# Splitting the PSUM-to-SBUF copy of the transposed attention probabilities between the Scalar and Vector engines in the late steps of the mixing pipeline

A Trainium2 kernel in raw Bass, reviewed for correctness before it was run.

## The reference

~~~python
import jax, jax.numpy as jnp
from jax import lax
import numpy as np
D_MODEL = 1024
BATCH = 1
SEQ = 2048
DEPTH = 2
CHUNK = 64
D_MIX = D_MODEL
HEAD_DIM = 64
ATT_WIDTH = D_MIX // 2
ATT_HEADS = ATT_WIDTH // HEAD_DIM
ATT_KV_HEADS = ATT_HEADS // 4
ATT_GROUP = ATT_HEADS // ATT_KV_HEADS
KV_WIDTH = ATT_KV_HEADS * HEAD_DIM
WINDOW = 128
WINDOW_CHUNKS = WINDOW // CHUNK
POOL_WIDTH = D_MIX // 4
POOL_WINDOWS = (2, 4, 8, 16)
POOL_GROUPS = len(POOL_WINDOWS)
POOL_GROUP_DIM = POOL_WIDTH // POOL_GROUPS
RET_WIDTH = D_MIX // 4
RET_HEADS = RET_WIDTH // HEAD_DIM
ROPE_BASE = 10000.0
IN_SIZES = (ATT_WIDTH, KV_WIDTH, KV_WIDTH, POOL_WIDTH, RET_WIDTH, RET_WIDTH, RET_WIDTH, RET_WIDTH)
D_IN = sum(IN_SIZES)
IN_SPLITS = [int(s) for s in np.cumsum(IN_SIZES)[:-1]]
N_EXPERTS = 32
N_EXPERT_GROUPS = 8
EXPERTS_PER_GROUP = N_EXPERTS // N_EXPERT_GROUPS
TOP_K = 2
D_EXPERT = D_MODEL // 2
EPS = 1e-6
kernel_name = "hybrid_swa_pool_retention_grouped_moe"
def rms_norm(x, g=None):
    xf = x.astype(jnp.float32)
    y = xf * lax.rsqrt(jnp.mean(xf * xf, axis=-1, keepdims=True) + EPS)
    if g is not None:
        y = y * g.astype(jnp.float32)
    return y.astype(x.dtype)
def rope(x, pos):
    half = x.shape[-1] // 2
    freq = 1.0 / (ROPE_BASE ** (jnp.arange(half, dtype=jnp.float32) / half))
    ang = pos[:, None] * freq[None, :]
    cos = jnp.cos(ang)[None, :, None, :]
    sin = jnp.sin(ang)[None, :, None, :]
    x1, x2 = x[..., :half], x[..., half:]
    return jnp.concatenate([x1 * cos - x2 * sin, x1 * sin + x2 * cos], axis=-1)
def _chunk_context(t):
    nc = t.shape[1]
    parts = []
    for j in range(WINDOW_CHUNKS - 1, -1, -1):
        if j == 0:
            parts.append(t)
        else:
            pad = [(0, 0), (j, 0)] + [(0, 0)] * (t.ndim - 2)
            parts.append(jnp.pad(t, pad)[:, :nc])
    return jnp.concatenate(parts, axis=2)
def sliding_window_sink_attention(q, k, v, q_gain, k_gain, sinks):
    b, s, _ = q.shape
    nc = s // CHUNK
    q = rms_norm(q.reshape(b, s, ATT_HEADS, HEAD_DIM), q_gain)
    k = rms_norm(k.reshape(b, s, ATT_KV_HEADS, HEAD_DIM), k_gain)
    v = v.reshape(b, s, ATT_KV_HEADS, HEAD_DIM)
    qb = q.reshape(b, nc, CHUNK, ATT_KV_HEADS, ATT_GROUP, HEAD_DIM)
    kb = _chunk_context(k.reshape(b, nc, CHUNK, ATT_KV_HEADS, HEAD_DIM))
    vb = _chunk_context(v.reshape(b, nc, CHUNK, ATT_KV_HEADS, HEAD_DIM))
    sc = jnp.einsum('bnqhgd,bnkhd->bnhgqk', qb, kb).astype(jnp.float32) * (HEAD_DIM ** -0.5)
    key_shift = WINDOW_CHUNKS - 1 - jnp.arange(WINDOW_CHUNKS * CHUNK) // CHUNK
    valid = jnp.arange(nc)[:, None] >= key_shift[None, :]
    sc = jnp.where(valid[None, :, None, None, None, :], sc, jnp.finfo(jnp.float32).min)
    sink = jnp.broadcast_to(sinks.astype(jnp.float32).reshape(1, 1, ATT_KV_HEADS, ATT_GROUP, 1, 1),
                            sc.shape[:-1] + (1,))
    p = jax.nn.softmax(jnp.concatenate([sc, sink], axis=-1), axis=-1)[..., :-1]
    o = jnp.einsum('bnhgqk,bnkhd->bnqhgd', p.astype(vb.dtype), vb)
    return o.reshape(b, s, ATT_WIDTH)
def multiscale_pool(u, pool_w, pool_scale):
    b, s, _ = u.shape
    uf = u.astype(jnp.float32)
    cs = jnp.cumsum(uf, axis=1)
    t1 = jnp.arange(1, s + 1, dtype=jnp.float32)[None, :, None]
    outs = []
    for gi, w in enumerate(POOL_WINDOWS):
        sl = slice(gi * POOL_GROUP_DIM, (gi + 1) * POOL_GROUP_DIM)
        c = cs[..., sl]
        shifted = jnp.pad(c, ((0, 0), (w, 0), (0, 0)))[:, :s]
        mean = (c - shifted) / jnp.minimum(t1, float(w))
        outs.append(mean - uf[..., sl])
    d = jnp.stack(outs, axis=2)
    y = jnp.einsum('bsgc,gce->bsge', d, pool_w.astype(jnp.float32)).reshape(b, s, POOL_WIDTH)
    return (y * pool_scale.astype(jnp.float32)).astype(u.dtype)
def retention(q, k, v, g, pos):
    b, s, _ = q.shape
    nc = s // CHUNK
    q = rope(q.astype(jnp.float32).reshape(b, s, RET_HEADS, HEAD_DIM), pos)
    k = rope(k.astype(jnp.float32).reshape(b, s, RET_HEADS, HEAD_DIM), pos) * (HEAD_DIM ** -0.5)
    v = v.astype(jnp.float32).reshape(b, s, RET_HEADS, HEAD_DIM)
    gamma = 1.0 - jnp.power(2.0, -5.0 - jnp.arange(RET_HEADS, dtype=jnp.float32))
    idx = jnp.arange(CHUNK, dtype=jnp.float32)
    diff = idx[:, None] - idx[None, :]
    dmask = jnp.where(diff >= 0, gamma[:, None, None] ** jnp.maximum(diff, 0.0), 0.0)
    qc = q.reshape(b, nc, CHUNK, RET_HEADS, HEAD_DIM)
    kc = k.reshape(b, nc, CHUNK, RET_HEADS, HEAD_DIM)
    vc = v.reshape(b, nc, CHUNK, RET_HEADS, HEAD_DIM)
    inner = jnp.einsum('bnqhd,bnkhd->bnhqk', qc, kc) * dmask
    inner = jnp.einsum('bnhqk,bnkhe->bnqhe', inner, vc)
    zeta = gamma[:, None] ** (CHUNK - 1.0 - idx)[None, :]
    xi = gamma[:, None] ** (idx + 1.0)[None, :]
    kv = jnp.einsum('bnkhd,hk,bnkhe->bnhde', kc, zeta, vc)
    decay = (gamma ** CHUNK)[None, :, None, None]
    def step(state, kv_n):
        return decay * state + kv_n, state
    _, r_prev = lax.scan(step, jnp.zeros((b, RET_HEADS, HEAD_DIM, HEAD_DIM), jnp.float32),
                         jnp.moveaxis(kv, 1, 0))
    r_prev = jnp.moveaxis(r_prev, 0, 1)
    cross = jnp.einsum('bnqhd,hq,bnhde->bnqhe', qc, xi, r_prev)
    y = rms_norm(inner + cross).reshape(b, s, RET_WIDTH)
    return (jax.nn.silu(g.astype(jnp.float32)) * y).astype(g.dtype)
def moe_ffn(h, router_w, router_b, w_gate, w_up, w_down):
    b, s, d = h.shape
    t = b * s
    hf = h.reshape(t, d)
    scores = jax.nn.sigmoid(jnp.dot(hf.astype(jnp.float32), router_w.astype(jnp.float32)))
    biased = (scores + router_b.astype(jnp.float32)).reshape(t, N_EXPERT_GROUPS, EXPERTS_PER_GROUP)
    group_score = lax.top_k(biased, 2)[0].sum(-1)
    _, g_idx = lax.top_k(group_score, 1)
    in_group = jnp.take_along_axis(biased, g_idx[:, :, None], axis=1)[:, 0]
    _, local = lax.top_k(in_group, TOP_K)
    e_idx = g_idx * EXPERTS_PER_GROUP + local
    gate_w = jnp.take_along_axis(scores, e_idx, axis=1)
    gate_w = gate_w / jnp.sum(gate_w, axis=-1, keepdims=True)
    flat_e = e_idx.reshape(-1)
    order = jnp.argsort(flat_e)
    tok = order // TOP_K
    sizes = jnp.bincount(flat_e, length=N_EXPERTS).astype(jnp.int32)
    xs = hf[tok]
    a = lax.ragged_dot(xs, w_gate, sizes)
    u = lax.ragged_dot(xs, w_up, sizes)
    ys = lax.ragged_dot(jax.nn.silu(a) * u, w_down, sizes)
    y = jnp.zeros_like(ys).at[order].set(ys).reshape(t, TOP_K, d)
    out = jnp.einsum('tkd,tk->td', y, gate_w.astype(y.dtype))
    return out.reshape(b, s, d)
def setup_inputs(seed: int = 0) -> dict:
    key = jax.random.key(seed)
    ks = jax.random.split(key, 16)
    f32 = jnp.float32
    n = lambda k, shape, sc: jax.random.normal(k, shape, f32) * sc
    return {
        "x": n(ks[0], (BATCH, SEQ, D_MODEL), 1.0),
        "norm_mix": 1.0 + n(ks[1], (DEPTH, D_MODEL), 0.1),
        "w_in": n(ks[2], (DEPTH, D_MODEL, D_IN), D_MODEL ** -0.5),
        "q_norm": 1.0 + n(ks[3], (DEPTH, HEAD_DIM), 0.1),
        "k_norm": 1.0 + n(ks[4], (DEPTH, HEAD_DIM), 0.1),
        "sinks": n(ks[5], (DEPTH, ATT_HEADS), 0.5),
        "pool_w": n(ks[6], (DEPTH, POOL_GROUPS, POOL_GROUP_DIM, POOL_GROUP_DIM), POOL_GROUP_DIM ** -0.5),
        "pool_scale": 1.0 + n(ks[7], (DEPTH, POOL_WIDTH), 0.1),
        "w_out": n(ks[8], (DEPTH, D_MIX, D_MODEL), 0.5 * D_MIX ** -0.5),
        "norm_ffn": 1.0 + n(ks[9], (DEPTH, D_MODEL), 0.1),
        "router_w": n(ks[10], (D_MODEL, N_EXPERTS), D_MODEL ** -0.5),
        "router_b": n(ks[11], (N_EXPERTS,), 0.01),
        "w_gate": n(ks[12], (DEPTH, N_EXPERTS, D_MODEL, D_EXPERT), D_MODEL ** -0.5),
        "w_up": n(ks[13], (DEPTH, N_EXPERTS, D_MODEL, D_EXPERT), D_MODEL ** -0.5),
        "w_down": n(ks[14], (DEPTH, N_EXPERTS, D_EXPERT, D_MODEL), 0.5 * D_EXPERT ** -0.5),
    }
def reference(x, norm_mix, w_in, q_norm, k_norm, sinks, pool_w, pool_scale, w_out,
              norm_ffn, router_w, router_b, w_gate, w_up, w_down):
    pos = jnp.arange(x.shape[1], dtype=jnp.float32)
    for l in range(DEPTH):
        h = rms_norm(x, norm_mix[l])
        proj = jnp.einsum('bsd,de->bse', h, w_in[l])
        q_a, k_a, v_a, u_b, q_c, k_c, v_c, g_c = jnp.split(proj, IN_SPLITS, axis=-1)
        y_a = sliding_window_sink_attention(q_a, k_a, v_a, q_norm[l], k_norm[l], sinks[l])
        y_b = multiscale_pool(u_b, pool_w[l], pool_scale[l])
        y_c = retention(q_c, k_c, v_c, g_c, pos)
        mix = jnp.concatenate([y_a, y_b, y_c], axis=-1)
        x = x + jnp.einsum('bse,ed->bsd', mix, w_out[l])
        x = x + moe_ffn(rms_norm(x, norm_ffn[l]), router_w, router_b, w_gate[l], w_up[l], w_down[l])
    return x
_drawn_inputs = setup_inputs
def setup_inputs(seed=0):
    import zlib
    import numpy as np
    out = dict(_drawn_inputs(seed))
    spreads = {}
    factors = {'sinks': 6.636}
    for name, (base, spread) in spreads.items():
        noise = np.random.default_rng([zlib.crc32(name.encode()), seed]).standard_normal(out[name].shape)
        drawn = base * np.exp(spread * noise) if base else spread * noise
        out[name] = __import__('jax').numpy.asarray(drawn.astype(out[name].dtype))
    for name, factor in factors.items():
        out[name] = (out[name] * factor).astype(out[name].dtype)
    return out
~~~

## The kernel before

This version passed the check below.

Parts that the change does not touch are left out, as marked.

~~~python
from contextlib import ExitStack
import numpy as np
import concourse.bass as bass
from concourse import mybir
P = 128
SEQ, D, DEPTH = 2048, 1024, 2
TILES = SEQ // P
DC = D // P
DIN = 2048
HD = 64
QW, KVW, UW, RW = 512, 128, 256, 256
Q0, K0, V0 = 0, QW, QW + KVW
U0 = V0 + KVW
RQ0 = U0 + UW
RV0, RG0 = RQ0 + 2 * RW, RQ0 + 3 * RW
NE, DE = 32, 512
FC = DE // P
NT = 168
WIDTHS = (P,) + (NT,) * 3 + (155,) * 3 + (150,) * 3 + (145,) + (140,) * 3 + (135,) * 3 + (130,) + (P,) * 14
GROUPS = tuple(-(-w // 32) for w in WIDTHS)
BY_ROWS = tuple(w == P for w in WIDTHS)
PARTS = tuple(2 if r else g for r, g in zip(BY_ROWS, GROUPS))
ADDS = tuple((2 if i == len(GROUPS) - 1 else 1) if r else g for i, (r, g) in enumerate(zip(BY_ROWS, GROUPS)))
TURN_PARTS, TURN_ADDS, TURN_ROWS = sum(PARTS), sum(ADDS), sum(BY_ROWS)
GATHERS = (0,) + GROUPS[1:]
LANE_GATHERS = tuple(sum(GATHERS[b::2]) for b in range(2))
GMAX = max(GROUPS)
PIECE = D // 4
ROUNDS = -(-SEQ // NT)
STRIDE = ROUNDS * NT
PADS = 512
PAD_STORES = 2 * (PADS // P) + 2
EPS = 1e-6
BIG = 1e30
FIRST = 4096
ARENA = 25792
WINDOWS = (2, 4, 8, 16)
WHOLE = 3
FACTORED = range(2, 14)
LATE = TILES - 2
PRODS = 4 * WHOLE + 7 * len(FACTORED) + 4
ACT_OUTS = 4 * WHOLE + 4 * len(FACTORED) + 4
DVE_OUTS = 3 * len(FACTORED)
SLOTS = 4
FACTORED_BLOCKS = 7 * len(FACTORED)
BLOCKS = FACTORED_BLOCKS + 8
# ... lines 47 to 49 left out
ALU = mybir.AluOpType
ACT = mybir.ActivationFunctionType
X = mybir.AxisListType.X
CONSTS = {}
# ... lines 54 to 60 left out
NCONST = _at
def constant_arrays():
# ... lines 63 to 80 left out
    put("rev8", np.tile(8 - np.arange(8), (P, 1)))
    put("slot0", np.tile(STRIDE * np.arange(NE), (P, 1)))
    put("thr", np.tile(np.arange(ROUNDS), (P, 1)))
    put("keys", np.tile(32 - np.arange(32), (P, 1)))
    put("first", np.full((P, 32), FIRST * 32))
    put("place32", np.tile(np.arange(32), (P, 1)))
    put("per_width", np.tile(1.0 / np.array(WIDTHS), (P, 1)))
    put("offset", np.tile((1.015 + FIRST * (np.arange(32) == 0)) / np.array(WIDTHS), (P, 1)))
    put("token", i)
    put("ahead", np.tile((np.arange(4)[None, :] < np.arange(4)[:, None]).reshape(1, 16), (P, 1)))
    put("quarter", np.tile(i // 32, (1, GMAX)))
# ... lines 92 to 123 left out
def program(nc, x, small, w_in, w_out, w_gate, w_up, w_down, consts_d, rot_d, pads_d, out):
    hrows = nc.dram_tensor("hrows", (SEQ + PADS, D), F32).ap()
    table = nc.dram_tensor("table", (NE * STRIDE, 2), I32).ap()
    wt = nc.dram_tensor("wt", (8 * P, 2048), F32).ap()
    hpieces, opieces = (t.rearrange("t (a c) -> (t a) c", a=4) for t in (hrows, out))
    ohalves = out.rearrange("t (k c) -> (t k) c", k=2)
    with ExitStack() as ctx:
        def sb(name, cols, dt=F32):
            return ctx.enter_context(nc.sbuf_tensor(name, [P, cols], dt))
        def sem(name):
            return ctx.enter_context(nc.semaphore(name))
        bank = [ctx.enter_context(nc.psum_tensor(f"bank{i}", [P, 512], F32)) for i in range(8)]
        bA, bB, bC, bD, bE, bF, bIP0, bIP1 = bank
        bIP = [bIP0, bIP1]
        cst = sb("cst", NCONST)
# ... lines 139 to 206 left out
        pr = part("mix", 1024).rearrange("p (a g n) -> p a g n", a=2, g=4)
        prT = part("mix", 1024).rearrange("p (a g n) -> p a g n", a=2, g=4)
        made[0] = arena[:, probs_at:probs_at + 2048]
        v0w = [part("mix", 128) for _ in range(2)]
        dT = [part("mix", 256).rearrange("p (j n) -> p j n", j=2) for _ in range(2)]
        raw_uT, uT, sums, sums2 = (part("mix", 2 * (P + n)).rearrange("p (j n) -> p j n", j=2) for n in (0, 16, 16, 16))
        logits4 = part("mix", P)
        state = [part("mix", 128).rearrange("p (j e) -> p j e", j=2) for _ in range(2)]
        kv = part("mix", 128).rearrange("p (j e) -> p j e", j=2)
        ysq, z = (part("mix", 256).rearrange("p (a j e) -> p a j e", a=2, j=2) for _ in range(2))
        yc = part("mix", 256)
        squares = part("mix", 512).bitcast(mybir.dt.bfloat16)
        mixT_flat = part("mix", D)
        mixT = mixT_flat.rearrange("p (d n) -> p d n", d=DC)
        es, sc, bi, losses = (part("mix", 32) for _ in range(4))
        r32, oh1, oh2, pick, slots, junk = (part("mix", 32) for _ in range(6))
        g2, g2n = part("mix", 16).rearrange("p (g k) -> p g k", g=8), part("mix", 16).rearrange("p (g k) -> p g k", g=8)
        g8 = [part("mix", 8) for _ in range(6)]
        slotf = part("mix", 2)
        first_hot, first_pick, first_at = part("mix", 32), part("mix", 32), part("mix", 2)
        spots = [rt[0].rearrange("p n h d -> p (n h d)")[:, P * k:P * k + P] for k in range(2)]
        by_column = [proj[0][:, D * k:D * k + D] for k in range(2)]
        sloti = [sb(f"sloti{b}", 2, I32) for b in range(2)]
        pay = [sb(f"pay{b}", 4, I32) for b in range(2)]
        xg, ysb = ([part("moe", GMAX * PIECE) for _ in range(2)] for _ in range(2))
        xT_all = [part("moe", DC * 32 * GMAX) for _ in range(2)]
        sgm_all, hTm_all = (part("moe", FC * NT) for _ in range(2))
        rows0 = xg[0][:, 0:D]
        piece = part("moe", NE * GMAX).bitcast(I32).rearrange("p (i g) -> p i g", i=NE)
        consts_full, pad_rows = sem("consts_full"), sem("pad_rows")
        par_full, wout_full = sem("par_full"), sem("wout_full")
        ring_full = [sem(f"ring_full{k}") for k in range(SLOTS)]
        made_ready, made_stored = sem("made_ready"), [sem(f"made_stored{k}") for k in range(3)]
        prod_done, act_out, dve_out = sem("prod_done"), sem("act_out"), sem("dve_out")
        sums_ready, pe_sumsq, row_norm = sem("sums_ready"), sem("pe_sumsq"), sem("row_norm")
        win_full = [sem(f"win_full{n}") for n in range(4)]
        win0_full = [sem(f"win0_full{q}") for q in range(4)]
        xr_full, rt_full = ([sem(f"{n}_full{b}") for b in range(2)] for n in ("xr", "rt"))
        xq_full = sem("xq_full")
        x_stored, h_stored, table_clear = sem("x_stored"), sem("h_stored"), sem("table_clear")
        w_full = [[sem(f"w_full{g}{b}") for b in range(2)] for g in range(3)]
        tab_full = [sem(f"tab_full{j}") for j in range(4)]
        slots_written, added = sem("slots_written"), sem("added")
        gathered = [sem(f"gathered{b}") for b in range(2)]
        order_ready = sem("order_ready")
        early_in, spots_ready, pe_numbers, columns_ready = sem("early_in"), sem("spots_ready"), sem("pe_numbers"), sem("columns_ready")
        tab0_in, rows0_in, chosen_ready, down_half = sem("tab0_in"), sem("rows0_in"), sem("chosen_ready"), sem("down_half")
        pe_rows0, xT_part = sem("pe_rows0"), sem("xT_part")
        sumsq_f, hT_ready = sem("sumsq_f"), sem("hT_ready")
        qk_ready, rope_ready, pe_qkrT = sem("qk_ready"), sem("rope_ready"), sem("pe_qkrT")
        qkT_ready, rT_ready, pe_scores = sem("qkT_ready"), sem("rT_ready"), sem("pe_scores")
        neg_max, exp_done, probs_ready = sem("neg_max"), sem("exp_done"), sem("probs_ready")
        inner_ready, pe_h2T, h2T_ready, pe_router = sem("inner_ready"), sem("pe_h2T"), sem("h2T_ready"), sem("pe_router")
        pe_ykv, kvd_read, ysq_ready, z_ready = sem("pe_ykv"), sem("kvd_read"), sem("ysq_ready"), sem("z_ready")
        tanh_gate, silu_ready, yc_ready = sem("tanh_gate"), sem("silu_ready"), sem("yc_ready")
        pe_pT, pT_ready, maps_ready, pe_fold, fold_ready = sem("pe_pT"), sem("pT_ready"), sem("maps_ready"), sem("pe_fold"), sem("fold_ready")
        pe_uT, uT_ready, pool_ready = sem("pe_uT"), sem("uT_ready"), sem("pool_ready")
        pe_ycT, ycT_ready, pe_pv, attn_ready = sem("pe_ycT"), sem("ycT_ready"), sem("pe_pv"), sem("attn_ready")
        vw_ready = sem("vw_ready")
        pe_oproj, x_new = sem("pe_oproj"), sem("x_new")
        hq_full, pe_parts, h2T_half, r2_ready, sumsq_2, h2n_ready = sem("hq_full"), sem("pe_parts"), sem("h2T_half"), sem("r2_ready"), sem("sumsq_2"), sem("h2n_ready")
        parts_read, exp_router, picks_ready, pe_rank = sem("parts_read"), sem("exp_router"), sem("picks_ready"), sem("pe_rank")
        rank_read = sem("rank_read")
        slots_ready = sem("slots_ready")
        passed = sem("passed")
        slots_free = sem("slots_free")
        rounds_ready, keys_ready, pe_order = sem("rounds_ready"), sem("keys_ready"), sem("pe_order")
        gu_done, down_done = sem("gu_done"), sem("down_done")
        x_turned, xT_ready = sem("x_turned"), sem("xT_ready")
        y_turned, y_scaled = sem("y_turned"), sem("y_scaled")
        silu_done, hid_ready = sem("silu_done"), sem("hid_ready")
        x_adds = sem("x_adds")
        block = ctx.enter_context(nc.Block())
        def gu_at(f, k, w):
            n = 2 * f + k
            return (bC, bD, bE)[n // 3][:, (n % 3) * w:(n % 3) * w + w]
        def at_width(tile, w):
            n = tile.shape[1] // NT
            return tile[:, 0:n * w].rearrange("p (n w) -> p n w", w=w)
        def xT_at(b, w):
            return xT_all[b].rearrange("p (n w) -> p n w", n=DC)[:, :, 0:w]
        def windows(tile, at, n, stride, w):
            g = -(-w // 32)
            step = w // g
            first = tile[:, at:at + 32]
            return bass.AP(first.tensor, first.offset, [first.ap[0], [stride, n], [step, g], [1, 32]])
        def tables_to(i):
            return sum(5 if BY_ROWS[k] else 4 for k in range(1, i + 1) if k % 4 == i % 4)
        def lane_gathers_to(i):
            return sum(GATHERS[i % 2:i + 1:2])
        def wait_alone(e, s, value):
# ... lines 298 to 345 left out
        def _(e):
# ... lines 347 to 349 left out
            with e.Fori(0, DEPTH) as l:
# ... lines 351 to 514 left out
                R = read_rounds(e, l)
# ... lines 516 to 545 left out
        def _(e):
# ... lines 547 to 567 left out
            with e.Fori(0, DEPTH) as l:
# ... lines 569 to 641 left out
                R = read_rounds(e, l)
# ... lines 643 to 705 left out
        def _(e):
# ... lines 707 to 711 left out
            with e.Fori(0, DEPTH) as l:
# ... lines 713 to 721 left out
                e.wait_ge(consts_full, 16)
                a(warm[:, :], cst[:, 0:1], ACT.Copy)
                e.drain()
                e.wait_ge(par_full, (l + 1) * 16)
# ... lines 726 to 737 left out
                def whole_columns(t, n):
                    e.wait_ge(prod_done, whole_prod(l, t, n))
                    if t == 0:
                        e.wait_ge(row_norm, l + 1)
                        a(columns(t, n), bIP[n % 2][:, :], ACT.Copy, scale=stat[:, 0:1]).then_inc(act_out, 1)
                    else:
                        a(columns(t, n), bIP[n % 2][:, :], ACT.Copy).then_inc(act_out, 1)
                def partial_columns(s, i):
                    n = 2 * (s % 2)
                    t, u = pair_of(s)
                    e.wait_ge(prod_done, prod_of(l, s, (0, 2, 4, 5)[i]))
                    a((columns(t, n), columns(u, n), columns(u, n + 1), columns(t, n + 1))[i], bIP0[:, :], ACT.Copy).then_inc(act_out, 1)
                def folded(j):
                    e.wait_ge(pe_fold, l * 2 + j + 1)
                    for k in range(2):
                        a(wout[:, 4 + j, 512 * k:512 * k + 512], (bC, bD, bE, bF)[2 * j + k][:, :], ACT.Copy)
                    e.drain().then_inc(fold_ready, 1)
                def step(s, b, front, back, tail):
# ... lines 756 to 774 left out
                    if back:
                        e.wait_ge(pe_qkrT, t0)
                        for g in range(2):
                            a(qT[:, g].rearrange("p c j n -> p j c n"),
                              bC[:, 256 * g:256 * g + 256].rearrange("p (j c n) -> p j c n", j=2, c=2), ACT.Copy, scale=qgs[:, 0:1])
                        a(kTr[:, :, :, o], bD[:, 0:256].rearrange("p (g c n) -> p g c n", g=2, c=2), ACT.Copy,
                          scale=kg).then_inc(qkT_ready, 1)
                        a(rT.rearrange("p j n -> p (j n)"), bE[:, :], ACT.Copy).then_inc(rT_ready, 1)
                        wait_columns(e.wait_ge, l, s - 1, 3)
                        a(eg, rows_of(s - 1)[:, RG0:RG0 + RW], ACT.Tanh, scale=0.5).then_inc(tanh_gate, 1)
# ... lines 785 to 789 left out
                    if back:
                        e.wait_ge(neg_max, t0)
                        for k in range(2):
                            for g in range(4):
                                n = 4 * k + g
                                a(pr[:, k, g], (bC, bD)[k][:, g * P:(g + 1) * P], ACT.Exp, bias=stat[:, 16 + n:17 + n],
                                  scale=1.0, accum_out=stat[:, 24 + n:25 + n])
                        a(stat[:, 40:48], stat[:, 32:40], ACT.Exp).then_inc(exp_done, 1)
# ... lines 798 to 803 left out
                    def router_in():
                        e.wait_ge(pe_parts, t0 - 1)
                        a(logits4, bA[:, 0:P], ACT.Copy).then_inc(parts_read, 1)
                    def router():
                        e.wait_ge(r2_ready, t0 - 1)
                        e.wait_ge(pe_router, t0 - 1)
                        a(es, bA[:, 256:288], ACT.Exp, scale=stat[:, 1:2]).then_inc(exp_router, 1)
                    def sumsq_new(s, o):
                        e.wait_ge(x_new, (l * TILES + s) * 2)
                        at = 62 if s + 1 < LATE else 4
                        a(squares, xr[o], ACT.Square, accum_out=stat[:, at:at + 1]).then_inc(sumsq_2, 1)
                    def h2T_in():
                        e.wait_ge(pe_h2T, l * 2 + s - TILES + 1)
                        a(h2T[:, 4:8], bB[:, :].rearrange("p (d n) -> p d n", d=4), ACT.Copy).then_inc(h2T_half, 1)
                        if s > TILES:
                            a(h2T[:, 0:4], bA[:, :].rearrange("p (d n) -> p d n", d=4), ACT.Copy)
                            e.drain().then_inc(h2T_ready, 1)
                    if tail and not back:
                        h2T_in()
                    if s in FACTORED:
                        partial_columns(s, 2)
                    if tail and s != TILES:
                        router_in()
                    if tail and not back:
                        router()
                        own = xr[1 - TILES % 2]
                        a(by_column[1].rearrange("p (d a i) -> p a d i", a=4, d=DC), own.rearrange("p (a d i) -> p a d i", a=4, d=DC),
                          ACT.Copy, scale=stat[:, 5:6]).then_inc(columns_ready, 1)
                        a(hq, own, ACT.Copy, scale=stat[:, 5:6]).then_inc(h2n_ready, 1)
                    if back:
                        e.wait_ge(pe_ykv, t0)
                        for k in range(2):
                            a(ysq[:, k], (bE, bF)[k][:, 256:384].rearrange("p (h e) -> p h e", h=2), ACT.Square)
                        e.drain().then_inc(ysq_ready, 1)
                    if front:
                        if s > 0:
                            e.wait_ge(pool_ready, t0)
                        e.wait_ge(pe_uT, t0 + 1)
                        for k in range(2):
                            i = a(raw_uT[:, k], bC[:, P * k:P * k + P], ACT.Copy)
                        i.then_inc(uT_ready, 1)
                    if tail and back and s != TILES:
                        router()
                    if s == 1:
                        whole_columns(2, 2)
                    if s in FACTORED:
                        partial_columns(s, 3)
                    if back:
                        e.wait_ge(pe_pT, t0)
                        for k in range(2):
                            a(prT[:, k].rearrange("p g n -> p (g n)"), (bC, bD)[k][:, :], ACT.Copy)
                        e.drain().then_inc(pT_ready, 1)
                        if s == TILES:
                            sumsq_new(TILES - 1, b)
                            h2T_in()
                    if s in (TILES - 2, TILES - 1):
                        whole_columns(TILES - 1, 2 * (s - TILES + 2) + 1)
                    if back:
                        e.wait_ge(pe_pv, t0)
                        a(mixT[:, 0:4].rearrange("p j n -> p (j n)"), bF[:, :], ACT.Copy).then_inc(attn_ready, 1)
                        e.wait_ge(pe_ycT, t0)
                        a(mixT[:, 6:8].rearrange("p j n -> p (j n)"), bE[:, 0:256], ACT.Copy, scale=0.5).then_inc(ycT_ready, 1)
                        if s == 1:
                            whole_columns(2, 3)
                        if s == TILES:
                            router_in()
                            router()
                            e.wait_ge(h2n_ready, t0 - 1)
                            a(by_column[0].rearrange("p (d a i) -> p a d i", a=4, d=DC), h2n.rearrange("p (a d i) -> p a d i", a=4, d=DC),
                              ACT.Copy).then_inc(columns_ready, 1)
                        if s != TILES - 1:
                            sumsq_new(s, o)
                steps(e, step)
                def rows0_in_columns(turn):
                    e.wait_ge(pe_rows0, turn + 1)
                    for d in range(4):
                        a(xT_at(0, P)[:, d], bC[:, d * P:(d + 1) * P], ACT.Copy, scale=gffn8[:, d:d + 1])
                    e.drain().then_inc(xT_part, 1)
                rows0_in_columns(e.snap(turns))
                R = read_rounds(e, l)
                wait_alone(e, h_stored, (l + 1) * TILES * 16)
                wait_alone(e, x_stored, (l + 1) * TILES * 16)
                with e.Fori(0, R) as r:
                    h = e.snap(halves)
                    turn = e.snap(turns)
                    with e.If(r > 0):
                        rows0_in_columns(turn)
                    def y_scale(i, b):
                        if BY_ROWS[i]:
                            weight = tab0[:, 1:2] if i == 0 else tab[:, i, GMAX - 1, 1:2]
                            if i == 0:
                                wait_alone(e, tab0_in, turn * 16 + 16)
                            if i >= 2:
                                e.wait_ge(x_adds, h * 2 + i)
                            for k in range(2):
                                if k == 0:
                                    e.wait_ge(down_half, turn * TURN_ROWS + sum(BY_ROWS[:i + 1]))
                                else:
                                    e.wait_ge(down_done, h * 2 + i + 3)
                                a(ysb[b][:, 512 * k:512 * k + 512], (bF, bIP0)[k][:, :], ACT.Copy,
                                  scale=weight.bitcast(F32)).then_inc(y_scaled, 1)
                            e.drain().then_inc(y_turned, 1)
                            return
                        e.wait_ge(y_turned, h * 2 + i + 2)
                        for g in range(GROUPS[i]):
                            y = ysb[b][:, g * PIECE:(g + 1) * PIECE]
                            a(y, y, ACT.Copy, scale=tab[:, i, g, 1:2].bitcast(F32)).then_inc(y_scaled, 1)
                    def expert(i, half, b, w):
                        n = h * 2 + i
# ... lines 913 to 915 left out
                        e.wait_ge(gu_done, n * 2 + 5)
                        a(sgm[:, 0:2], bC[:, 0:3 * w].rearrange("p (k n) -> p k n", n=w)[:, 0::2], ACT.Silu).then_inc(silu_done, 1)
                        a(sgm[:, 2], gu_at(2, 0, w), ACT.Silu).then_inc(silu_done, 1)
                        e.wait_ge(gu_done, n * 2 + 6)
# ... lines 920 to 925 left out
        def _(e):
# ... lines 927 to 963 left out
            with e.Fori(0, DEPTH) as l:
# ... lines 965 to 1018 left out
                def qk_sums(s):
# ... lines 1020 to 1024 left out
                    e.drain()
                    if s < 2 or s >= LATE:
                        rstd(stat[:, 52:62], (stat[:, 52:62], HD))
                        return
# ... lines 1029 to 1069 left out
                def step(s, b, front, back, tail):
# ... lines 1071 to 1109 left out
                    if back:
                        e.wait_ge(pe_scores, t0)
                        for k in range(2):
                            v.tensor_tensor(iT.rearrange("p (j a) n -> p a j n", a=2)[:, k],
                                            (bE, bF)[k][:, 0:256].rearrange("p (j n) -> p j n", j=2),
                                            bc(causal.unsqueeze(1), [P, 2, P]), ALU.mult)
                        e.drain().then_inc(inner_ready, 1)
                        if isinstance(s, int) and s == 1:
                            for k in range(2):
                                v.memset((bC, bD)[k][:, :].rearrange("p (g c n) -> p g c n", g=2, c=2)[:, :, 0, 64:128], -3e38)
                            e.drain()
                        for k in range(2):
                            v.tensor_reduce(stat[:, 8 + 4 * k:12 + 4 * k], (bC, bD)[k][:, :].rearrange("p (g n) -> p g n", g=4),
                                            X, ALU.max)
                        e.drain()
                        v.tensor_tensor(stat[:, 8:16], stat[:, 8:16], sink, ALU.max)
                        e.drain()
                        v.tensor_scalar(stat[:, 16:24], stat[:, 8:16], -1.0, None, ALU.mult)
                        v.tensor_tensor(stat[:, 32:40], sink, stat[:, 8:16], ALU.subtract)
                        e.drain().then_inc(neg_max, 1)
                    if tail and s != TILES:
                        if back:
                            h2T_in()
                        else:
                            norm_2(TILES)
                            e.wait_ge(pe_numbers, l + 1)
                            spot(0)
                    if s == TILES:
                        add_x(TILES - 1, b, 1)
                    if back:
                        e.wait_ge(tanh_gate, t0)
                        v.scalar_tensor_tensor(out=sg, in0=eg, scalar=1.0, in1=rows_of(s - 1)[:, RG0:RG0 + RW],
                                               op0=ALU.add, op1=ALU.mult).then_inc(silu_ready, 1)
                        e.wait_ge(exp_done, t0)
                        v.tensor_tensor(stat[:, 24:32], stat[:, 24:32], stat[:, 40:48], ALU.add)
                        e.drain()
                        v.reciprocal(stat[:, 24:32], stat[:, 24:32])
                        e.drain()
                        v.tensor_tensor(pr.rearrange("p a g n -> p (a g) n"), pr.rearrange("p a g n -> p (a g) n"),
                                        bc(stat[:, 24:32].unsqueeze(2), [P, 8, P]), ALU.mult).then_inc(probs_ready, 1)
                    if front and back:
                        qk_scaled(s)
                    if back:
                        e.wait_ge(pe_ykv, t0)
                        v.tensor_tensor(kv, bB[:, 0:128].rearrange("p (j e) -> p j e", j=2), state[o], ALU.add)
                        e.drain().then_inc(kvd_read, 1)
                        v.tensor_tensor(state[b], kv, bc(const("gamma").unsqueeze(2), [P, 2, HD]), ALU.mult)
                    if s in FACTORED:
                        finish_columns(s, 1)
                    if back:
                        e.wait_ge(ysq_ready, t0)
                        v.tensor_reduce(stat[:, 48:52], ysq.rearrange("p a j e -> p (a j) e"), X, ALU.add)
                        e.drain()
                        if s + 3 < TILES:
                            e.wait_ge(pe_sumsq, l * (TILES - 1) + s + 3)
                            rstd(zrf, (stat[:, 48:52], HD), (bB[:, 256:260], D))
                        else:
                            rstd(zr, (stat[:, 48:52], HD))
                        for k in range(2):
                            v.tensor_tensor(z[:, k], (bE, bF)[k][:, 256:384].rearrange("p (h e) -> p h e", h=2),
                                            bc(zr[:, 2 * k:2 * k + 2].unsqueeze(2), [P, 2, HD]), ALU.mult)
                        e.drain().then_inc(z_ready, 1)
                    if s == TILES:
                        h2T_in()
                        norm_2(TILES - 1)
                    if tail and s < TILES:
                        route(l, s, b)
                    elif s > TILES:
                        pick_experts(l, s)
                    if s == TILES:
                        pick_experts(l, s)
                    if s in FACTORED:
                        finish_columns(s, 2)
                    if s > 0 and s + 3 < TILES:
                        norm_of(s + 3)
                    if back and tail and s < TILES - 1:
                        place(l, s, b)
                    if s > 0 and s + 3 < TILES:
                        turn_of(s + 3)
                    if back and s < TILES - 1:
                        add_x(s, o, 0)
                        if s == TILES - 2:
                            choose()
                        add_x(s, o, 1)
                        if s % 2 and s < 12:
                            add_blocks(s)
                        if s + 1 >= LATE:
                            norm_2(s)
                    elif s == TILES:
# ... lines 1199 to 1352 left out
                R = read_rounds(e, l)
                wait_alone(e, h_stored, (l + 1) * TILES * 16)
                with e.Fori(0, R) as r:
# ... lines 1356 to 1381 left out
                    def expert(i, half, b, w):
# ... lines 1383 to 1388 left out
                        e.wait_ge(silu_done, n * 3 + 2)
                        v.tensor_tensor(hTm[:, 1:3], sgm[:, 1:3], bD[:, 0:3 * w].rearrange("p (k n) -> p k n", n=w)[:, 0::2],
                                        ALU.mult).then_inc(hid_ready, 1)
                        e.wait_ge(silu_done, n * 3 + 3)
# ... lines 1393 to 1399 left out
        def _(e):
# ... lines 1401 to 1411 left out
            with e.Fori(0, DEPTH) as l:
# ... lines 1413 to 1418 left out
                def step(s, b, front, back, tail):
# ... lines 1420 to 1492 left out
                    def u_turn():
# ... lines 1494 to 1498 left out
                        for k in range(2):
                            i = tr(bC[:, P * k:P * k + P], rows_of(s)[:, U0 + P * k:U0 + P * k + P])
                        i.then_inc(pe_uT, 1)
                    def y_at(a, j):
# ... lines 1503 to 1544 left out
                    if back:
# ... lines 1546 to 1553 left out
                        for j in range(4):
                            tr(bC[:, j * P:(j + 1) * P], qn[:, j * P:(j + 1) * P])
                        for g in range(2):
                            tr(bD[:, g * P:(g + 1) * P], kn[:, g * P:(g + 1) * P])
                        e.wait_ge(rope_ready, t0)
                        for j in range(4):
                            i = tr(bE[:, j * P:(j + 1) * P], rk[:, j * P:(j + 1) * P])
                        i.then_inc(pe_qkrT, 1)
                    def fold(j):
                        e.wait_ge(wout_full, (l + 1) * 16)
                        e.wait_ge(maps_ready, l + 1)
                        for k in range(2):
                            i = mm((bC, bD, bE, bF)[2 * j + k][:, :], pw[:, j], wout[:, 4 + j, 512 * k:512 * k + 512], start=True, stop=True)
                        i.then_inc(pe_fold, 1)
                    if s == 0:
# ... lines 1569 to 1586 left out
                    if back:
                        e.wait_ge(qkT_ready, t0)
                        for g in range(2):
                            for c in range(2):
                                for a in range(2):
                                    ph = slice(64 * a, 64 * a + 64)
                                    q = qT[ph, g, c].rearrange("p j n -> p (j n)")
                                    at = (2 * g + c) * P
                                    dst = (bC, bD)[a]
                                    if c == 0:
                                        f = kTr[ph, g].rearrange("p c r n -> p (c r) n")
# ... lines 1598 to 1621 left out
                    fill(2)
                    fill(3)
                    fill(4)
                    if tail and s != TILES:
                        router_parts()
                    if back and s + 3 < TILES:
                        sumsq(s + 3)
                    if back:
                        rv = rows_of(s - 1)[:, RV0:RV0 + RW]
                        for h in range(4):
                            ph = slice(64 * (h % 2), 64 * (h % 2) + 64)
                            mm(bB[ph, 64 * (h // 2):64 * (h // 2) + 64], rk[:, 256 + 64 * h:320 + 64 * h],
                               rv[:, 64 * h:64 * h + 64], start=True, stop=True)
                        e.wait_ge(inner_ready, t0)
                        for a in range(2):
                            for j in range(2):
                                hh = 2 * j + a
                                i = mm(y_at(a, j), iT[:, hh], rv[:, 64 * hh:64 * hh + 64], start=False, stop=True, skip_group_check=True)
                        i.then_inc(pe_ykv, 1)
                    if front and back:
                        u_turn()
                    if tail and s != TILES:
                        router_fold()
                    if s == TILES:
                        for k in range(2):
                            e.wait_ge(x_new, (t0 - 2) * 2 + k + 1)
                            project(t0, o, k, (0, 2))
                        e.wait_ge(rank_read, t0 - 1)
                        e.wait_ge(kvd_read, t0)
                        h2T_turn(b)
                    fill(5)
                    if back:
                        e.wait_ge(probs_ready, t0)
                        if front:
                            e.wait_ge(uT_ready, t0 + 1)
                        for a in range(2):
                            for g in range(4):
                                i = tr((bC, bD)[a][:, g * P:(g + 1) * P], pr[:, a, g])
                        i.then_inc(pe_pT, 1)
                    fill(6)
                    if back:
                        e.wait_ge(pT_ready, t0)
                        e.wait_ge(vw_ready, t0)
                        e.wait_ge(z_ready, t0)
                        for g in range(2):
                            for c in range(2):
                                for a in range(2):
                                    ph = slice(64 * a, 64 * a + 64)
                                    val = (v0w[o] if c == 0 else rows_of(s - 1)[:, V0:V0 + KVW])[:, 64 * g:64 * g + 64]
                                    dst = bF[ph, :].rearrange("p (j n) -> p j n", j=4)[:, 2 * g:2 * g + 2, 64 * c:64 * c + 64]
                                    i = mm(dst, val, prT[:, a, 2 * g + c], start=True, stop=True)
                        i.then_inc(pe_pv, 1)
                        e.wait_ge(yc_ready, t0)
                        for j in range(2):
                            i = tr(bE[:, j * P:(j + 1) * P], yc[:, j * P:(j + 1) * P])
                        i.then_inc(pe_ycT, 1)
                    fill(7)
                    if back and s < TILES - 1:
                        for k in range(2):
                            if s == 1:
                                e.wait_ge(act_out, whole_out(l, 2, 2 + k))
                            elif s in FACTORED:
                                e.wait_ge(*((dve_out, dve_of(l, s, 2)) if k else (act_out, act_of(l, s, 3))))
                            else:
                                e.wait_ge(act_out, whole_out(l, TILES - 1, k))
                            project(t0, o, k, (0, DC))
                            if k == 0 and tail:
                                rank(t0)
                    elif s == TILES:
                        project(t0, o, 0, (2, 6))
                        router_parts()
                        project(t0, o, 0, (6, DC))
                        router_fold()
                        project(t0, o, 1, (2, DC))
                        rank(t0)
                    elif tail:
                        if not back:
                            rows_turn(e.snap(turns))
                            add_spots(0)
                            idle_products(7)
                            e.wait_ge(rank_read, t0 - 1)
                            rank(t0)
                            idle_products(4)
                            add_spots(1).then_inc(pe_rows0, 1)
                            idle_products(7)
                def rows_turn(turn):
                    wait_alone(e, rows0_in, turn * 16 + 16)
                    for d in range(DC):
                        dst = (bC, bIP1)[d // 4][:, d % 4 * P:d % 4 * P + P]
                        for a in range(4):
                            at = a * PIECE + d * 32
# ... lines 1713 to 1715 left out
                def add_spots(k):
                    e.wait_ge(columns_ready, l * 2 + k + 1)
                    e.wait_ge(spots_ready, l * 2 + k + 1)
                    for d in range(DC):
                        j = mm((bC, bIP1)[d // 4][:, d % 4 * P:d % 4 * P + P], by_column[k][:, d * P:d * P + P], spots[k], start=False, stop=True, skip_group_check=True)
                    return j
                steps(e, step)
# ... lines 1723 to 1774 left out
                R = read_rounds(e, l)
# ... lines 1776 to 1786 left out
_SMALL = ["norm_mix", "norm_ffn", "q_norm", "k_norm", "sinks", "pool_w", "pool_scale", "router_w", "router_b"]
def kernel(**inputs):
# ... lines 1789 to 1798 left out
    args = [nc.dram_tensor(name, a.shape, mybir.dt.from_np(a.dtype), kind="ExternalInput").ap()
            for name, a in arrays.items()]
    out = nc.dram_tensor("out", (SEQ + PADS, D), F32, kind="ExternalOutput").ap()
# ... lines 1802 to 1805 left out
~~~

## The change

In the last three steps that have a back half (`s` = 14, 15, 16) the Scalar engine is on the critical path between the probability transposes and the value products. The change gives one half of that copy, `bD` into `prT[:, 1]`, to the Vector engine, while the Scalar engine still copies `bC` into `prT[:, 0]`. A new semaphore `pT_half` tells the Tensor engine that the Vector half is in place, and the value products wait for both halves. Earlier steps keep both copies on the Scalar engine.

~~~diff
--- before.py
+++ after.py
@@ -251,8 +251,9 @@
         order_ready = sem("order_ready")
         early_in, spots_ready, pe_numbers, columns_ready = sem("early_in"), sem("spots_ready"), sem("pe_numbers"), sem("columns_ready")
         tab0_in, rows0_in, chosen_ready, down_half = sem("tab0_in"), sem("rows0_in"), sem("chosen_ready"), sem("down_half")
         pe_rows0, xT_part = sem("pe_rows0"), sem("xT_part")
+        pT_half = sem("pT_half")
         sumsq_f, hT_ready = sem("sumsq_f"), sem("hT_ready")
         qk_ready, rope_ready, pe_qkrT = sem("qk_ready"), sem("rope_ready"), sem("pe_qkrT")
         qkT_ready, rT_ready, pe_scores = sem("qkT_ready"), sem("rT_ready"), sem("pe_scores")
         neg_max, exp_done, probs_ready = sem("neg_max"), sem("exp_done"), sem("probs_ready")
@@ -849,10 +850,11 @@
                     if s in FACTORED:
                         partial_columns(s, 3)
                     if back:
                         e.wait_ge(pe_pT, t0)
-                        for k in range(2):
-                            a(prT[:, k].rearrange("p g n -> p (g n)"), (bC, bD)[k][:, :], ACT.Copy)
+                        a(prT[:, 0].rearrange("p g n -> p (g n)"), bC[:, :], ACT.Copy)
+                        if s < LATE:
+                            a(prT[:, 1].rearrange("p g n -> p (g n)"), bD[:, :], ACT.Copy)
                         e.drain().then_inc(pT_ready, 1)
                         if s == TILES:
                             sumsq_new(TILES - 1, b)
                             h2T_in()
@@ -1148,8 +1150,11 @@
                         v.tensor_tensor(pr.rearrange("p a g n -> p (a g) n"), pr.rearrange("p a g n -> p (a g) n"),
                                         bc(stat[:, 24:32].unsqueeze(2), [P, 8, P]), ALU.mult).then_inc(probs_ready, 1)
                     if front and back:
                         qk_scaled(s)
+                    if back and s >= LATE:
+                        e.wait_ge(pe_pT, t0)
+                        v.tensor_copy(prT[:, 1].rearrange("p g n -> p (g n)"), bD[:, :]).then_inc(pT_half, 1)
                     if back:
                         e.wait_ge(pe_ykv, t0)
                         v.tensor_tensor(kv, bB[:, 0:128].rearrange("p (j e) -> p j e", j=2), state[o], ALU.add)
                         e.drain().then_inc(kvd_read, 1)
@@ -1660,8 +1665,10 @@
                         i.then_inc(pe_pT, 1)
                     fill(6)
                     if back:
                         e.wait_ge(pT_ready, t0)
+                        if s >= LATE:
+                            e.wait_ge(pT_half, l * (TILES + 1 - LATE) + s + 1 - LATE)
                         e.wait_ge(vw_ready, t0)
                         e.wait_ge(z_ready, t0)
                         for g in range(2):
                             for c in range(2):
~~~

## The check

The check is the build for the chip, then a run in the instruction-level simulator with its race detector on. The run must end, and the outputs must be finite and agree with the reference within bounds. The ways it can end:

A. it passes
B. a data race: two accesses to the same memory (SBUF, PSUM or DRAM) that nothing orders, a PSUM bank conflict among them
C. a semaphore race: a wait that different increments can meet, or an increment or clear that is not ordered with a wait and can change what the wait sees
D. deadlock or hang: instructions wait on each other for ever, whether the build finds the cycle, the simulator stops, or the run times out
E. NaN or inf turns up in an output or on the way
F. wrong values: finite, but they differ from the reference by more than the check allows
G. a read of memory that was never written or still holds another tile's data, or an access out of bounds
H. the build refuses the kernel: no space, an operand or instruction that the hardware rules do not allow, or a check of the builder such as low-precision accumulation
I. the chip stops the program with an error

## The review, before the run

**Which steps change.** `LATE = TILES - 2` is 14. Uses such as `if s == TILES:` inside `if back:` show that the back half runs for `s` = 1..16. The new Vector block `if back and s >= LATE` therefore runs at `s` = 14, 15 and 16, three times per layer.

**Counts of `pT_half`.** The wait is `l * (TILES + 1 - LATE) + s + 1 - LATE`, which is `3l + s - 13`. That gives 1, 2, 3 in layer 0 and 4, 5, 6 in layer 1. There is one increment per step from one engine, so the counts match.

**Data ordering of the copy.**
- `bD` is written by the transposes ending in `i.then_inc(pe_pT, 1)`. The Vector engine waits `pe_pT >= t0` before reading it.
- `prT[:, 1]` was last read by the previous step's value products. These precede this step's transposes in PE order, so the same wait covers them.
- The new readers wait on `pT_half`, which is attached to the copy itself.
- PE's next use of `bD` comes after that wait.
- The Scalar engine reads `bC` while the Vector engine reads `bD`. These are different banks, so there is no collision.
- Shapes are [128, 512] fp32 on both sides. Values are unchanged.

**Where the new wait sits in the Vector stream.** This deserves the least trust. The wait on `pe_pT` is placed ahead of:

`e.wait_ge(pe_ykv, t0)` … `v.tensor_tensor(kv, bB[:, 0:128]…)` … `e.drain().then_inc(kvd_read, 1)`.

So from `s` = 14 on, this step's `kvd_read` increment happens only after this step's `pe_pT`. The question is whether PE needs `kvd_read` of the same step before it issues the transposes.

At `s` = 14 and 15 the visible PE code between `pe_ykv` and `pe_pT` is `u_turn()`, `router_fold()`, `fill(5)` and the waits on `probs_ready` and `uT_ready`. `probs_ready` is incremented before the new wait. `uT_ready` comes from the Scalar engine, ahead of its own `pe_pT` wait. Nothing visible there needs `kvd_read`, so these two steps should go through.

At `s` = 16 PE runs a special block between the two:

`e.wait_ge(x_new, (t0 - 2) * 2 + k + 1)`, `project(...)`, `e.wait_ge(rank_read, t0 - 1)`, `e.wait_ge(kvd_read, t0)`, `h2T_turn(b)`.

Only after this block come `e.wait_ge(probs_ready, t0)` and the transposes that increment `pe_pT`.

The numbers for layer 0 at `s` = 16, with `t0` = 16:
- `kvd_read` is incremented once per back step, so it stands at 15 after step 15. PE's wait for 16 needs the increment of step 16 itself.
- The Vector engine reaches that increment only after `e.wait_ge(pe_pT, 16)`.
- `pe_pT` stands at 15. Its sixteenth increment lies behind PE's wait for `kvd_read` 16.

PE waits on Vector and Vector waits on PE, with no third engine able to supply either count. The Scalar engine also stops, at its own `pe_pT` wait.

The PE wait is needed. `h2T_in` on the Scalar engine reads all of `bB`, so `h2T_turn` must not overwrite the state product in `bB[:, 0:128]` before the Vector engine has read it. Before the change the Vector engine read `bB` right after `pe_ykv`, which PE signals before this block, so there was no cycle.

The deadlock would go if the copy came after the `kvd_read` drain, or if step 16 were left out on all three engines with the counts adjusted.

**Other risks.** The arena overlap of `made[0]` with `pr`/`prT` is old, and the Scalar engine has written that region since step 1. The added semaphore is one more of a limited number, and the previous count built. There is no low-precision or dtype change.

A 2%, B 1%, C 0.5%, D 95%, E 0.2%, F 0.5%, G 0.3%, H 0.4%, I 0.1%

Forecast: D

## The result

The version deadlocked.

~~~text
DeadlockException: Deadlock detected!
simulate(): machine quiescent with 43 timeline(s) still parked — deadlock:
  core 0 I-11684: parked on SemWait { wait: SyncWait { sync_type: semaphore, id: 182, ant_name: Some("pe_pT"), wait_mode: sem_ge_reg, wait_value: None, wait_reg: Some("DVE_tmp_11657") }, receive_overhead_ns: 7 }
  core 0 I-11686: parked on DeviceAcquire { device: Engine { engine: DVE, component: WAIT_STAGE }, role: OTHER, parts: DeviceParts { mask: 65535, mode: 0 } }
  core 0 I-11687: parked on DeviceAcquire { device: Engine { engine: DVE, component: WAIT_STAGE }, role: OTHER, parts: DeviceParts { mask: 65535, mode: 0 } }
  core 0 I-1400: parked on SemWait { wait: SyncWait { sync_type: semaphore, id: 202, ant_name: Some("h2n_ready"), wait_mode: sem_ge_reg, wait_value: None, wait_reg: Some("SP_tmp_1132") }, receive_overhead_ns: 0 }
  core 0 I-16330: parked on DeviceAcquire { device: Engine { engine: PE, component: WAIT_STAGE }, role: OTHER, parts: DeviceParts { mask: 65535, mode: 0 } }
  core 0 I-16330: parked on SemWait { wait: SyncWait { sync_type: semaphore, id: 176, ant_name: Some("kvd_read"), wait_mode: sem_ge_reg, wait_value: None, wait_reg: Some("PE_tmp_15676") }, receive_overhead_ns: 29 }
  core 0 I-16331: parked on DeviceAcquire { device: Engine { engine: PE, component: WAIT_STAGE }, role: OTHER, parts: DeviceParts { mask: 65535, mode: 0 } }
  core 0 I-16332: parked on DeviceAcquire { device: Engine { engine: PE, component: WAIT_STAGE }, role: OTHER, parts: DeviceParts { mask: 65535, mode: 0 } }
  core 0 I-16333: parked on DeviceAcquire { device: Engine { engine: PE, component: WAIT_STAGE }, role: OTHER, parts: DeviceParts { mask: 65535, mode: 0 } }
  core 0 I-16334: parked on DeviceAcquire { device: Engine { engine: PE, component: WAIT_STAGE }, role: OTHER, parts: DeviceParts { mask: 65535, mode: 0 } }
  core 0 I-16335: parked on DeviceAcquire { device: Engine { engine: PE, component: WAIT_STAGE }, role: OTHER, parts: DeviceParts { mask: 65535, mode: 0 } }
  core 0 I-16336: parked on DeviceAcquire { device: Engine { engine: PE, component: WAIT_STAGE }, role: OTHER, parts: DeviceParts { mask: 65535, mode: 0 } }
  core 0 I-16337: parked on DeviceAcquire { device: Engine { engine: PE, component: WAIT_STAGE }, role: OTHER, parts: DeviceParts { mask: 65535, mode: 0 } }
  core 0 I-16338: parked on DeviceAcquire { device: Engine { engine: PE, component: ISSUE_QUEUE }, role: OTHER, parts: DeviceParts { mask: 65535, mode: 0 } }
[cut]
~~~

## The repair

A later version passed the same check. Against the failing version:

~~~diff
--- before.py
+++ after.py
@@ -1145,26 +1145,26 @@
                         e.wait_ge(exp_done, t0)
                         v.tensor_tensor(stat[:, 24:32], stat[:, 24:32], stat[:, 40:48], ALU.add)
                         e.drain()
                         v.reciprocal(stat[:, 24:32], stat[:, 24:32])
                         e.drain()
                         v.tensor_tensor(pr.rearrange("p a g n -> p (a g) n"), pr.rearrange("p a g n -> p (a g) n"),
                                         bc(stat[:, 24:32].unsqueeze(2), [P, 8, P]), ALU.mult).then_inc(probs_ready, 1)
                     if front and back:
                         qk_scaled(s)
-                    if back and s >= LATE:
-                        e.wait_ge(pe_pT, t0)
-                        v.tensor_copy(prT[:, 1].rearrange("p g n -> p (g n)"), bD[:, :]).then_inc(pT_half, 1)
                     if back:
                         e.wait_ge(pe_ykv, t0)
                         v.tensor_tensor(kv, bB[:, 0:128].rearrange("p (j e) -> p j e", j=2), state[o], ALU.add)
                         e.drain().then_inc(kvd_read, 1)
                         v.tensor_tensor(state[b], kv, bc(const("gamma").unsqueeze(2), [P, 2, HD]), ALU.mult)
+                    if back and s >= LATE:
+                        e.wait_ge(pe_pT, t0)
+                        v.tensor_copy(prT[:, 1].rearrange("p g n -> p (g n)"), bD[:, :]).then_inc(pT_half, 1)
                     if s in FACTORED:
                         finish_columns(s, 1)
                     if back:
                         e.wait_ge(ysq_ready, t0)
                         v.tensor_reduce(stat[:, 48:52], ysq.rearrange("p a j e -> p (a j) e"), X, ALU.add)
                         e.drain()
                         if s + 3 < TILES:
                             e.wait_ge(pe_sumsq, l * (TILES - 1) + s + 3)
                             rstd(zrf, (stat[:, 48:52], HD), (bB[:, 256:260], D))
~~~

## Which parts matter

Each of these was run through the same check:

- only the part of the repair at lines 1154 to 1156 (from `if back and s >= LATE:`) of the failing version: deadlocked, as before
- only the part of the repair at lines 1162 to 1162 (from `if s in FACTORED:`) of the failing version: deadlocked, as before

## Why

The fault is the position of the new block in the Vector engine's stream. The version puts

`e.wait_ge(pe_pT, t0)`
`v.tensor_copy(prT[:, 1].rearrange("p g n -> p (g n)"), bD[:, :]).then_inc(pT_half, 1)`

ahead of the block that ends in `e.drain().then_inc(kvd_read, 1)`. At `s` = 14, 15 and 16 the Vector engine therefore cannot raise `kvd_read` until the Tensor engine has finished the same step's probability transposes.

At `s == TILES` the Tensor engine's order is:
1. It raises `pe_ykv`.
2. It projects, then waits with `e.wait_ge(rank_read, t0 - 1)` and `e.wait_ge(kvd_read, t0)`.
3. It runs `h2T_turn(b)`.
4. It waits for `probs_ready`, transposes, and reaches `i.then_inc(pe_pT, 1)`.

The Vector engine's order in that step is `probs_ready`, the new wait on `pe_pT`, and only then the wait on `pe_ykv`, the add from `bB`, and `kvd_read`.

Both semaphores rise once per back step. The back half runs for `s` = 1 to 16, so `t0` is 16 at step 16 of layer 0. The fifteen earlier back steps have left each semaphore at 15. The Tensor engine needs `kvd_read` at 16, which lies behind the Vector engine's wait for `pe_pT` at 16. That sixteenth `pe_pT` lies behind the Tensor engine's wait. Neither count has another source in the printed code.

The message shows both ends. I-11684 is parked on `pe_pT` with a Vector engine register, and the Vector instructions I-11686 and I-11687 are held at its wait stage. I-16330 is parked on `kvd_read` with a Tensor engine register, and the Tensor instructions I-16331 onward are held behind it. The parked wait on `h2n_ready` carries an SP register. It reads as a consequence, since a pair of waits that block each other does not need it.

Steps 14 and 15 have no such cycle in the printed lines, because the printed Tensor wait on `kvd_read` stands under `if s == TILES:`.

The repair moves the three-line block below the `kvd_read` increment and the `state[b]` update. Between `probs_ready` and `kvd_read` of step 16 the Vector engine then waits only for `pe_ykv`, which the Tensor engine raises before its own wait on `kvd_read`; the Vector engine adds from `bB` and raises `kvd_read`. The Tensor engine goes on to the transposes, and the wait on `pe_pT` is met afterwards. This is a cure: no wait is dropped and no count changes. `pT_half` still rises three times per layer against the wait `l * (TILES + 1 - LATE) + s + 1 - LATE`.

The part runs show that both halves of the move are needed.
- Removing the early block alone deadlocks. No `pT_half` increment is then left for the Tensor engine's wait, which the code places first at step 14.
- Adding the late block alone deadlocks. The early wait on `pe_pT` still stands before `kvd_read`.

The traces of those two runs are not printed, so these reasons come from the code. The repair has no line outside the move.

The message prints no step, layer or awaited value. Step 16 follows from the placement of the one printed Tensor wait on `kvd_read`, and layer 0 from its running first. The body of `h2T_turn` is left out. That it overwrites `bB` is inferred from the Scalar engine's `h2T_in`, which reads all of `bB`.

## On a chip

It would hang on a chip too: each engine runs its own stream, and both streams wait on a semaphore whose next increment lies behind the other's wait. This rests on the order of waits in the code and on the Trainium skill's page "Debugging Trainium Hangs", which names an unsatisfiable set of semaphore waits as a cause of kernel hangs; no chip run is shown.

## The review in hindsight

The review was right on the letter and on the cause. The deciding step was to ask which increments the new wait now delays, not only whether the copied data was ordered: "The question is whether PE needs `kvd_read` of the same step before it issues the transposes."

It then took steps 14 and 15 apart from step 16. Steps 14 and 15 were closed from the printed Tensor code, and the special block at `s == TILES` was found with both semaphores at 15 and both waits at 16. The message shows exactly that pair, `pe_pT` on the Vector engine and `kvd_read` on the Tensor engine.

Its first remedy, placing the copy after the `kvd_read` drain, is the repair that passed. Its second, leaving step 16 out on all three engines, is not run. No real flaw shows.

## What to carry to other kernels

When work with a new wait moves onto another engine, list every increment that stands after the wait in that engine's stream, and check that whoever supplies the wait does not need one of them first. Do this for each special step of the pipeline: here the printed code closes the cycle only in the last step that has a back half, where the Tensor engine runs an extra block. A correct count and a correct data order for the new semaphore do not rule out a cycle through older ones.
